# A change to a kernel

A Trainium2 kernel in Tile. Each change is traced through the code before it is run; then its result is given, and at the end why.

## The inputs

From the reference program:

~~~python
D_MODEL = 1024
BATCH = 1
SEQ = 512
DEPTH = 1
DEC_BATCH = 8
DEC_SEQ = 8
PAST_LEN = 4096
PAGE_SIZE = 128
N_HEADS = 8
QK_NOPE = 64
QK_ROPE = 32
QK_HEAD = QK_NOPE + QK_ROPE
V_HEAD = 64
Q_LORA = 384
KV_LORA = 256
ROPE_THETA = 10000.0
ATTN_SCALE = QK_HEAD ** -0.5
Q_BLOCK = 128
CONV_DIM = 512
CONV_WIDTH = 3
D_FF = int(math.ceil(8 * D_MODEL / 3 / 256)) * 256
ALPHA = (2.0 * DEPTH) ** 0.25
BETA = (8.0 * DEPTH) ** -0.25
LN_EPS = 1e-5
RMS_EPS = 1e-6
SPLITS = [Q_LORA, Q_LORA + KV_LORA, Q_LORA + KV_LORA + QK_ROPE, Q_LORA + KV_LORA + QK_ROPE + 3 * CONV_DIM]
N_IN = SPLITS[-1] + 2 * D_MODEL
kernel_name = 'hybrid_mla_shortconv_adaln_deepnorm_step'
_first_inputs = setup_inputs
_narrow_inputs = setup_inputs
~~~

The reference program's inputs, by name, type and shape:

~~~text
x_prompt: float32 [1, 512, 1024]
x_sample: float32 [8, 8, 1024]
cache_kv_latent: float32 [1, 320, 128, 256]
cache_k_rope: float32 [1, 320, 128, 32]
state_conv: float32 [1, 8, 2, 512]
page_table: int32 [8, 32]
c_prompt: float32 [1, 1024]
c_sample: float32 [8, 1024]
w_ada: float32 [1, 1024, 6144]
b_ada: float32 [1, 6144]
w_in: float32 [1, 1024, 4256]
q_norm_g: float32 [1, 384]
kv_norm_g: float32 [1, 256]
w_uq: float32 [1, 384, 768]
w_ukv: float32 [1, 256, 8, 128]
w_oa: float32 [1, 512, 1024]
conv_w: float32 [1, 3, 512]
w_oc: float32 [1, 512, 1024]
w_o: float32 [1, 1024, 1024]
ln1_g: float32 [1, 1024]
ln1_b: float32 [1, 1024]
w_ff1: float32 [1, 1024, 2816]
w_ff3: float32 [1, 1024, 2816]
w_ff2: float32 [1, 2816, 1024]
ln2_g: float32 [1, 1024]
ln2_b: float32 [1, 1024]
~~~

## The kernel

This version passes the check below. Parts that the changes do not touch are left out, as marked.

~~~python
# ... lines 1 to 3 stand in the diff
F32 = mybir.dt.float32
F32R = mybir.dt.float32r
I32 = mybir.dt.int32
AF = mybir.ActivationFunctionType
ALU = mybir.AluOpType
AX = mybir.AxisListType
PSUM = bass.MemoryType.PSUM
D = 1024
SEQ = 512
NB = 8
NT = 8
NS = NB * NT
T = SEQ + NS
HT = T // 2
PB = SEQ - HT
HEADS = 8
QL = 384
KVL = 256
CD = 512
DFF = 2816
KFF = DFF // 128
PAST = 4096
PAGE = 128
# ... lines 27 to 32 stand in the diff
LN_EPS = 1e-5
RMS_EPS = 1e-6
NEG = -1e30
MULT, ADD, SUB, MAX = ALU.mult, ALU.add, ALU.subtract, ALU.max
V_BADA, V_QG, V_KVG, V_CW, V_L1G, V_L1B, V_L2G, V_L2B, NV = 0, 48, 51, 53, 65, 73, 81, 89, 97
def build(tc, a):
    nc = tc.nc
    n_pool = a["page"].shape[0]
    mm = nc.tensor.matmul
    dma = nc.sync.dma_start
# ... lines 43 to 46 left out
    def tt(out, in0, in1, op, eng=None):
        (eng or v).tensor_tensor(out=out, in0=in0, in1=in1, op=op)
    def split(src, hi, lo, eng=None):
        act(hi, src)
        tt(lo, src, hi.bitcast(F32), SUB, eng)
    pools = []
    def pool(name, **kw):
        p = tc.tile_pool(name=name, bufs=1, reuse_waits="tile", **kw)
        t = p.__enter__()
        pools.append((p, t))
        return t
    def close(t):
        p, u = pools.pop([x[1] for x in pools].index(t))
        p.__exit__(None, None, None)
# ... lines 61 to 64 left out
        return psp.tile([128, 512], F32, tag="sc", bufs=3, name="sc")
    def ps_pv():
        return psp.tile([128, 512], F32, tag="pv", bufs=2, name="pv")
    base = pool("base")
    ident = base.tile([128, 128], F32, name="ident")
# ... lines 70 to 83 stand in the diff
            else:
                hi, lo = (wp[0].tile([128, step], F32R, tag=x, bufs=wp[1], name=x)[:, :m] for x in ("wh", "wl"))
            split(raw[:, :m], hi, lo, eng)
            out.append((hi, lo))
        return out
    def mm3(ps, wh, wl, xh, xl, start, stop):
        mm(ps, lhsT=wl, rhs=xh, start=start, stop=False)
        mm(ps, lhsT=wh, rhs=xl, start=False, stop=False)
        mm(ps, lhsT=wh, rhs=xh, start=False, stop=stop)
# ... lines 93 to 95 left out
    def gpart(pss, piece, xss, c0, ks, n):
        for ps, xs in zip(pss, xss):
            for i, k in enumerate(ks):
                c = slice(c0 + 128 * i, c0 + 128 * i + 128)
                mm3(ps[:, :HT], piece[0][:, c], piece[1][:, c], *xs[k], k == 0, k == n - 1)
    def gemm(pss, w, xss, k0=0):
        per, n = w[0][0].shape[1] // 128, len(xss[0])
        for q in range(0, n, per):
            gpart(pss, w[(k0 + q) // per], xss, (k0 + q) % per * 128, range(q, min(q + per, n)), n)
    def halves(t):
        return [(t[:, 0, k], t[:, 1, k]) for k in range(t.shape[2])]
    def bc8(ap):
        return ap.unsqueeze(2).to_broadcast([128, NB, NT])
    def s88(ap):
        return ap.rearrange("p (b t) -> p b t", t=NT)
    def rsqrt(p, vv, out):
        s = p.tile([128, HT], F32, tag="rs", bufs=1, name="rs")
        r = p.tile([128, HT], F32, tag="rr", bufs=1, name="rr")
        for f in (lambda: nc.scalar.preload_act_table_set("natural_log_exp_and_others"),
                  lambda: nc.scalar.activation(out=s, in_=vv, func=AF.Ln),
                  lambda: nc.scalar.activation(out=r, in_=s, func=AF.Exp, scale=-0.5)):
            tc.keep_in_program_order(f())
        tt(s, r, r, MULT)
        tt(s, s, vv, MULT)
        v.tensor_scalar(out=s, in0=s, scalar1=-0.5, scalar2=1.5, op0=MULT, op1=ADD)
        tt(out, r, s, MULT)
    def rms(p, ps, out, n):
        vv = p.tile([128, HT], F32, tag="rv", bufs=1, name="rv")
        v.tensor_scalar(out=vv, in0=ps, scalar1=D / n, scalar2=RMS_EPS, op0=MULT, op1=ADD)
        rsqrt(p, vv, out)
    OT = pool("ot", side="right")
    oTh = OT.tile([128, 4, T], F32R, name="oTh")
    oTl = OT.tile([128, 4, T], F32R, name="oTl")
    YP = pool("y", side="right")
    ytile = YP.tile([128, 2, 4, T], F32R, tag="y", bufs=1, name="yt")
    keep = pool("keep")
    qs2 = keep.tile([128, 2, HEADS, NS], F32, name="qs2")
    qsn, qsr = qs2[:, 0], qs2[:, 1]
    krn = keep.tile([128, NS], F32R, name="krn")
# ... lines 135 to 147 stand in the diff
        acc = (ps or ps_acc)()
        for k in range(8):
            wa = p.tile([128, 1024], F32, tag="wa", bufs=bufs, name="wa")
            dma(out=wa, in_=a["w_ada"][u, k])
# ... lines 152 to 158 stand in the diff
            nc.tensor.transpose(pt[:, 128 * q:128 * q + 128], adas[:, 128 * q:128 * q + 128], ident)
        bb = vec[:, V_BADA + 8 * u:V_BADA + 8 * u + 8].rearrange("p (j q) -> p j q", q=2)
        aa = ada[:, u].rearrange("p (j q) r -> p j q r", q=2)
        for q in range(2):
            tt(aa[:, :, q], pt[:, 128 * q:128 * q + 128].rearrange("p (j r) -> p j r", r=32)[:, :, 0:9],
               bb[:, :, q].unsqueeze(2).to_broadcast([128, 4, 9]), ADD)
        if u in (0, 1):
# ... lines 166 to 172 stand in the diff
    first = [[ps_acc(), ps_acc()], [ps_acc(), ps_sc()], [ps_sc(), ps_sc()]]
    for u in range(2):
        for i, _ in enumerate(ada_mm(u, XP, 6, ps_pv)):
            if u == 0 and i == 6:
                dma(out=vec, in_=a["vec"])
                dma(out=ident, in_=a["ident"])
                v.memset(ones, 1.0 / D)
            if i in (6, 7):
                k0 = 4 * u + 2 * (i - 6)
                dma(out=x[:, k0:k0 + 2], in_=a["xT"][:, k0:k0 + 2])
        w1 = [wload(a["w_in"][m][:, 512 * u:512 * u + 512], 512)[0] for m in range(3)]
        for k in range(4 * u, 4 * u + 4):
            sh, sc = ada[:, u, k % 4], ada[:, u, 4 + k % 4]
            hf = XP.tile([128, T], F32, tag="hf", bufs=2, name="hf")
            v.tensor_scalar(out=hf[:, :SEQ], in0=x[:, k, :SEQ], scalar1=sc[:, 0:1], scalar2=sh[:, 0:1],
                            op0=MULT, op1=ADD)
            tt(s88(hf[:, SEQ:]), s88(x[:, k, SEQ:]), bc8(sc[:, 1:9]), MULT, g)
            tt(s88(hf[:, SEQ:]), s88(hf[:, SEQ:]), bc8(sh[:, 1:9]), ADD, g)
            for t, lo in ((HA, 0), (HB, HT)):
                split(hf[:, lo:lo + HT], t[:, 0, k], t[:, 1, k])
# ... lines 193 to 206 stand in the diff
    A2a = pool("a2a")
    kvf = A2a.tile([128, 2, T], F32, name="kvf")
    rst = A2a.tile([128, T], F32, name="rst")
    krt = A2a.tile([128, T], F32, name="krt")
    kra = A2a.tile([128, T], F32, name="kra")
    krb = A2a.tile([128, T], F32, name="krb")
    krh = A2a.tile([128, T], F32R, name="krh")
    krl = A2a.tile([128, T], F32R, name="krl")
    MT = {"kv": (0, 2), "kr": (2, 1), "q": (3, 3), "conv": (6, 12), "gc": (18, 8), "ga": (26, 8)}
    def win(i):
        return wload(a["w_in"][i])
    def dense(w, fn):
        pss = [ps_acc(), ps_acc()]
        gemm(pss, w, hs)
        for h_ in range(2):
            fn(pss[h_][:, :HT], h_, slice(h_ * HT, h_ * HT + HT))
    sls = [slice(0, HT), slice(HT, T)]
    sq = [A2a.tile([128, T], F32, name=f"sq{i}") for i in range(2)]
    for c in range(2):
        for ps, sl in zip(first[c], sls):
            act(kvf[:, c, sl], ps[:, :HT])
            act(sq[c][:, sl], ps[:, :HT], AF.Square)
    for h_ in range(2):
        sl = slice(h_ * HT, h_ * HT + HT)
        tt(sq[0][:, sl], sq[0][:, sl], sq[1][:, sl], ADD)
        ps = ps_sc()
        mm(ps[:, :HT], lhsT=ones, rhs=sq[0][:, sl], start=True, stop=True)
# ... lines 234 to 237 left out
        dma(out=a["lat"][c], in_=kvf[:, c])
        split(kvf[:, c], ckh[:, c], ckl[:, c])
    dma(out=krt, in_=a["krtab"])
    dma(out=nm, in_=a["nm"])
    for ps, sl in zip(first[2], sls):
# ... lines 243 to 246 left out
    dma(out=a["krope"], in_=kra[0:32])
# ... lines 248 to 255 left out
    dma(out=qtab, in_=a["qtab"])
    qf3 = [A2a.tile([128, T], F32, tag="qf3", bufs=2, name="qf3") for c in range(3)]
    qsum = A2a.tile([128, T], F32, name="qsum")
    for c in range(3):
        qg = vec[:, V_QG + c:V_QG + c + 1]
        def ev(ps, h_, sl, c=c, qg=qg):
            s = qsum if c == 0 else sq[1]
            act(s[:, sl], ps, AF.Square)
            if c:
                tt(qsum[:, sl], qsum[:, sl], sq[1][:, sl], ADD, g)
            act(qf3[c][:, sl], ps, AF.Copy, scale=qg)
        dense(win(3 + c), ev)
        split(qf3[c], qlh[:, c], qll[:, c])
    for h_ in range(2):
        sl = slice(h_ * HT, h_ * HT + HT)
        ps = ps_sc()
        mm(ps[:, :HT], lhsT=ones, rhs=qsum[:, sl], start=True, stop=True)
        rms(A2a, ps[:, :HT], rst[:, sl], QL)
        for o in range(2):
            tt(qtab[:, o, sl], qtab[:, o, sl], rst[:, sl], MULT)
    wv = wload(a["w_uv"])
    for tb in range(4):
        ps = ps_sc()
        ts = slice(128 * tb, 128 * tb + 128)
        for c in range(2):
            mm(ps, lhsT=ckl[:, c, ts], rhs=wv[c][0], start=c == 0, stop=False)
            mm(ps, lhsT=ckh[:, c, ts], rhs=wv[c][1], start=False, stop=False)
            mm(ps, lhsT=ckh[:, c, ts], rhs=wv[c][0], start=False, stop=c == 1)
        act(vt[:, tb], ps)
    ps = ps_sc()
    for c in range(2):
# ... lines 287 to 296 stand in the diff
        c0 = MT["conv"][0] + 3 * i
        cs = CV.tile([128, T], F32, tag="cs", bufs=1, name="cs")
        up = CV.tile([128, 594], F32, tag="up", bufs=1, name="up")
        cy = CV.tile([128, 594], F32, tag="cy", bufs=1, name="cy")
        upS = up[:, 514:].rearrange("p (b t) -> p b t", t=NT + 2)
        cyS = cy[:, 514:].rearrange("p (b t) -> p b t", t=NT + 2)
        dense(win(c0), lambda ps, h_, sl: act(cs[:, sl], ps))
        yield 1
        g.memset(up[:, 0:2], 0.0)
        g.tensor_copy(out=upS[:, :, 0:2], in_=st[:, i])
        def ev(ps, h_, sl):
            if h_ == 0:
                tt(up[:, 2:2 + HT], ps, cs[:, sl], MULT)
            else:
                tt(up[:, 2 + HT:514], ps[:, :PB], cs[:, HT:SEQ], MULT)
                tt(upS[:, :, 2:], s88(ps[:, PB:]), s88(cs[:, SEQ:]), MULT)
        dense(win(c0 + 1), ev)
        g.tensor_copy(out=co[:, i, 0:2], in_=up[:, 512:514])
        g.tensor_copy(out=co[:, i, 2:18].rearrange("p (b t) -> p b t", t=2), in_=upS[:, :, NT:])
        wc = [vec[:, V_CW + 3 * i + k:V_CW + 3 * i + k + 1] for k in range(3)]
        v.tensor_scalar(out=cy[:, :592], in0=up[:, 0:592], scalar1=wc[0], scalar2=None, op0=MULT)
        for k in (1, 2):
            v.scalar_tensor_tensor(out=cy[:, :592], in0=up[:, k:592 + k], scalar=wc[k], in1=cy[:, :592],
                                   op0=MULT, op1=ADD)
        yield 1
        yf = cs
        def ev(ps, h_, sl):
            if h_ == 0:
                tt(yf[:, sl], ps, cy[:, sl], MULT)
            else:
                tt(yf[:, HT:SEQ], ps[:, :PB], cy[:, HT:SEQ], MULT)
                tt(s88(yf[:, SEQ:]), s88(ps[:, PB:]), cyS[:, :, :NT], MULT)
        dense(win(c0 + 2), ev)
        split(yf, ytile[:, 0, i], ytile[:, 1, i])
        if i == 3:
            dma(out=a["conv"], in_=co)
        yield 1
    def fill_conv():
        for i in range(4):
            yield from conv_unit(i)
    gates = {}
    def fill_gates():
        gc = gates["gc"]
        for j in range(8):
            dense(win(MT["gc"][0] + j), lambda ps, h_, sl: act(gc[:, j, sl], ps))
            yield 1
        act(gc, gc, AF.Sigmoid)
        for j2 in range(4):
            w = wload(a["w_oc"][j2])
            for jj in range(2):
                j = 2 * j2 + jj
                pss = [ps_acc(), ps_acc()]
                gemm(pss, w, [[(ytile[:, 0, k, sl], ytile[:, 1, k, sl]) for k in range(4)] for sl in sls], 4 * jj)
                for ps, sl in zip(pss, sls):
                    tt(gc[:, j, sl], gc[:, j, sl], ps[:, :HT], MULT)
            yield 1
        ga = gates["ga"] = YP.tile([128, 8, T], F32, tag="y", bufs=1, name="ga")
        for j in range(8):
            dense(win(MT["ga"][0] + j), lambda ps, h_, sl: act(ga[:, j, sl], ps))
            yield 1
        act(ga, ga, AF.Sigmoid)
        yield 1
# ... lines 359 to 381 stand in the diff
        act(qsr[r2, h], qf[r2, SEQ:])
        return qhl
    offs = [0, 128, 384, 768]
    def prompt_units():
        for pr in range(4):
            ps = ps_sc()
            for c in range(2):
                ws = slice(128 * pr, 128 * pr + 128)
                mm3(ps, wukh[:, c, ws], wukl[:, c, ws], ckh[:, c, :SEQ], ckl[:, c, :SEQ], c == 0, c == 1)
            for o in range(2):
                r = slice(64 * o, 64 * o + 64)
                split(ps[r], kts[o][r, 0], kts[o][r, 1])
            Ss = []
            for o in range(2):
                q = q_unit(2 * pr + o)
                kt = kts[o]
                yield 1
                S = A2b.tile([128, 1280], F32, tag="S", bufs=2, name="S")
                Ss.append(S)
                sm = A2b.tile([128, 4, 4], F32, tag="sm", bufs=2, name="sm")
                for i in range(4):
                    n = 128 * (i + 1)
                    ps = ps_sc()
                    qs = slice(128 * i, 128 * i + 128)
                    mm3(ps[:, :n], q[:, 0, qs], q[:, 1, qs], kt[:, 0, :n], kt[:, 1, :n], True, True)
                    v.tensor_tensor_reduce(out=S[:, offs[i]:offs[i] + n], in0=ps[:, :n], in1=mask[:, SEQ - n:],
                                           scale=1.0, scalar=-3e38, op0=ADD, op1=MAX, accum_out=sm[:, 0, i:i + 1])
                v.tensor_scalar(out=sm[:, 1], in0=sm[:, 0], scalar1=-SCALE, scalar2=None, op0=MULT)
                for i in range(4):
                    sl = slice(offs[i], offs[i] + 128 * (i + 1))
                    act(S[:, sl], S[:, sl], AF.Exp, bias=sm[:, 1, i:i + 1], scale=SCALE, accum_out=sm[:, 2, i:i + 1])
                v.reciprocal(out=sm[:, 3], in_=sm[:, 2])
                for i in range(4):
                    sl = slice(offs[i], offs[i] + 128 * (i + 1))
                    v.tensor_scalar(out=S[:, sl], in0=S[:, sl], scalar1=sm[:, 3, i:i + 1], scalar2=None, op0=MULT)
                yield 1
            po = ps_pv()
            for kb in range(4):
                n = SEQ - 128 * kb
                pts = []
                for o in range(2):
                    pt = ps_sc()
                    for i in range(kb, 4):
                        nc.tensor.transpose(pt[:, 128 * (i - kb):128 * (i - kb) + 128],
                                            Ss[o][:, offs[i] + 128 * kb:offs[i] + 128 * kb + 128], ident)
                    pts.append(A2b.tile([128, SEQ], F32, tag="pt", bufs=4, name="pt"))
                    act(pts[o][:, :n], pt[:, :n])
                for o in range(2):
                    h = 2 * pr + o
                    mm(po[64 * o:64 * o + 64, 128 * kb:], lhsT=vt[:, kb, 64 * h:64 * h + 64], rhs=pts[o][:, :n],
# ... lines 432 to 457 stand in the diff
            qf_ = qr.rearrange("p i a e q -> p (i a) e q")
            zero = sel[:, :NS].unsqueeze(1).to_broadcast([128, 8, NS])
            act(qf_[64:128, :, 0], zero[64:128], scale=0.0)
            act(qf_[0:64, :, 1], zero[0:64], scale=0.0)
            ps = ps_sc()
            mm(ps, lhsT=sel, rhs=qsr, start=True, stop=True)
            for e in range(2):
                src = ps[64 * e:64 * e + 64].rearrange("p (h a e t) -> p e a h t", a=4, e=2, t=NT)[:, e]
                d = qr[64 * e:64 * e + 64].rearrange("p i a e (h t) -> p i e a h t", t=NT)[:, :, e]
                act(d[:, 0], src)
                tt(d[:, 1], src, d[:, 0].bitcast(F32), SUB)
            for c in range(2):
                ps = ps_sc()
                for k in range(4):
                    (wh, wl), w0 = wk[k // 2], 256 * (k % 2) + 128 * c
                    hh = slice(2 * k, 2 * k + 2)
# ... lines 474 to 501 stand in the diff
            n = NS if new else GK
            if new:
                smt[pa] = A3.tile([128, 8, NG + 1], F32, tag="sm", bufs=2, name="sm")
                kx = krn
            else:
                krh = A3.tile([128, GK], F32R, tag="krh", bufs=1, name="krh")
                kx = A3.tile([128, GK], F32R, tag="krx", bufs=2, name="krx")
                act(krh, pages["kr"])
                v.scalar_tensor_tensor(out=kx, in0=krh.bitcast(F32), scalar=nm, in1=pages["kr"], op0=MULT, op1=ADD)
            for c in range(2):
                for e in range(2):
                    rhs = cns[:, c] if new else pages[e][:, :, 128 * c:128 * c + 128]
                    mm(ps[rows(e), :n], lhsT=qa[:, c, 2 * pa + e], rhs=rhs, start=c == 0, stop=False)
            for i in (1, 0):
                mm(ps[:, :n], lhsT=qr[:, i, pa].rearrange("p e q -> p (e q)"), rhs=kx, start=False, stop=i == 0)
            return ps
        def values(pa, gg, ps, pages):
            sm = smt[pa]
            mx, gm, nb, ls, ll, cx = [sm[:, i] for i in range(6)]
            g0, g1 = slice(gg, gg + 1), slice(gg + 1, gg + 2)
            new = gg < 0
            k, np_, nj = (NS, NS, 1) if new else (GK, 128, GP)
            S = A3.tile([128, GK], F32, tag="S", bufs=2, name="S")
            if new:
                v.tensor_tensor_reduce(out=S[:, :NS], in0=ps[:, :NS], in1=smask[:, pa], scale=1.0, scalar=-3e38,
                                       op0=ADD, op1=MAX, accum_out=mx[:, g1])
            else:
                v.reduce_max(out=gm[:, g1], in_=ps, axis=AX.X)
                tt(mx[:, g1], mx[:, g0], gm[:, g1], MAX)
            v.tensor_scalar(out=nb[:, g1], in0=mx[:, g1], scalar1=-SCALE, scalar2=None, op0=MULT)
            act(S[:, :k], (S if new else ps)[:, :k], AF.Exp, bias=nb[:, g1], scale=SCALE,
                accum_out=(ll if new else ls)[:, g1])
            pt = ps_sc()
            for j in range(nj):
                nc.tensor.transpose(pt[:np_, 128 * j:128 * j + 128], S[:, np_ * j:np_ * j + np_], ident)
            pT = A3.tile([128, GP, 2, NS], F32, tag="pT", bufs=2, name="pT")
            src = pt[:np_, :128 * nj].rearrange("p (j e q) -> p j e q", j=nj, e=2)
            act(pT[:np_, :nj], src)
            pv = ps_pv()
            for j in range(nj):
                for e in range(2):
                    rhs = cn if new else pages[e][:, j, 256:]
                    mm(pv[rows(e), :KVL], lhsT=pT[:np_, j, e], rhs=rhs, start=j == 0, stop=j == nj - 1)
            if new:
                acct[pa] = A3.tile([128, KVL], F32, tag="acc", bufs=2, name="acc")
                act(acct[pa], pv[:, :KVL])
                return
            act(cx[:, g1], mx[:, g0], AF.Exp, bias=nb[:, g1], scale=SCALE)
            v.scalar_tensor_tensor(out=ll[:, g1], in0=ll[:, g0], scalar=cx[:, g1], in1=ls[:, g1], op0=MULT, op1=ADD)
            acc = acct[pa]
            v.scalar_tensor_tensor(out=acc, in0=acc, scalar=cx[:, g1], in1=pv[:, :KVL], op0=MULT, op1=ADD)
            if gg < NG - 1:
                return
            v.reciprocal(out=sm[:, 7, 0:1], in_=ll[:, NG:NG + 1])
            v.tensor_scalar(out=acc, in0=acc, scalar1=sm[:, 7, 0:1], scalar2=None, op0=MULT)
            pt = ps_sc()
            for c in range(2):
                nc.tensor.transpose(pt[:, 128 * c:128 * c + 128], acc[:, 128 * c:128 * c + 128], ident)
# ... lines 560 to 578 stand in the diff
                ws = slice(128 * pr, 128 * pr + 128)
                hh = slice(8 * c + 2 * pr, 8 * c + 2 * pr + 2)
                mm3(ps[:, 128 * pr:128 * pr + 128], wv[c][0][:, ws], wv[c][1][:, ws], olh[:, hh], oll[:, hh], c == 0, c == 1)
# ... lines 582 to 596 stand in the diff
    def woa(j, eng=None):
        return wload(a["w_oa"][j // 2][:, 512 * (j % 2):512 * (j % 2) + 512], 512, eng=eng)
# ... lines 599 to 606 stand in the diff
            for _ in range(3):
                next(ad, None)
# ... lines 609 to 638 stand in the diff
    xr = XB.tile([128, 8, T], F32, name="xr")
    rst1 = XB.tile([128, T], F32, name="rst1")
    l1 = XB.tile([128, 2, 8], F32, name="l1")
    WO = pool("wo")
    LN = pool("ln")
    for k in range(0, 8, 2):
        dma(out=xr[:, k:k + 2], in_=a["xT"][:, k:k + 2])
        act(xr[:, k:k + 2], xr[:, k:k + 2], AF.Copy, scale=ALPHA)
    def residual(ps, j, h_, gate):
        sl = slice(h_ * HT, h_ * HT + HT)
        if h_ == 0:
            v.scalar_tensor_tensor(out=xr[:, j, sl], in0=ps, scalar=gate[:, 0:1], in1=xr[:, j, sl], op0=MULT, op1=ADD)
        else:
            v.scalar_tensor_tensor(out=xr[:, j, HT:SEQ], in0=ps[:, :PB], scalar=gate[:, 0:1], in1=xr[:, j, HT:SEQ],
                                   op0=MULT, op1=ADD)
# ... lines 654 to 659 stand in the diff
            self.h_, self.j0 = h_, j0
            self.d = [xr[:, j, self.sl] for j in range(8)]
        def scratch(self, tag, bufs=1):
            return LN.tile([128, HT], F32, tag=tag, bufs=bufs, name=tag)
        def rows(self, product, gate):
            d, j0 = self.d, self.j0
            ssum = self.scratch("ssum")
            for j in range(j0):
# ... lines 668 to 675 stand in the diff
                tt(d[j], d[j], mu, SUB, g if j in (1, 3) else v)
            qs = self.scratch("qs")
            act(qs, d[0], AF.Square)
            for j in (2, 1, 4, 3, 5)[:j0 - 1]:
                sq_ = self.scratch("sq", 2)
                act(sq_, d[j], AF.Square)
# ... lines 682 to 693 stand in the diff
            self.p1, self.p2 = p1, p2
        def finish(self, rst, fn, first=None):
            dl, d2, vv = [self.scratch(t) for t in ("dl", "mu", "ssum")]
            act(d2, self.p1[:, :HT], AF.Square)
            act(dl, self.p1[:, :HT])
            v.scalar_tensor_tensor(out=vv, in0=self.p2[:, :HT], scalar=LN_EPS, in1=d2, op0=ADD, op1=SUB)
# ... lines 700 to 706 left out
    act(l1, vec[:, V_L1G:V_L1G + 16].rearrange("p (i j) -> p i j", i=2), AF.Copy, scale=ALPHA)
    gs = LN.tile([128, 8, 9], F32, tag="gs", bufs=1, name="gs")
    bs = LN.tile([128, 8, 9], F32, tag="bs", bufs=1, name="bs")
    def bc9(c):
        return vec[:, c:c + 8].unsqueeze(2).to_broadcast([128, 8, 9])
# ... lines 712 to 723 stand in the diff
        H2 = htile()
        n = Norm(h_, 5)
        n.rows(product, ada[:, 2])
        if h_ == 0:
# ... lines 728 to 738 stand in the diff
        rst = rst1[:, n.sl]
        def mod(j, sl, d, h_=h_, H2=H2, rst=rst):
            hf = LN.tile([128, HT], F32, tag="mf", bufs=2, name="hf2")
            m = PB if h_ else HT
            f, hi, lo = hf[:, :m], H2[:, 0, j, :m], H2[:, 1, j, :m]
            v.scalar_tensor_tensor(out=f, in0=d[:, :m], scalar=gs[:, j, 0:1], in1=rst[:, :m], op0=MULT, op1=MULT)
            act(hi, f, AF.Identity, bias=bs[:, j, 0:1])
            v.scalar_tensor_tensor(out=lo, in0=f, scalar=bs[:, j, 0:1], in1=hi.bitcast(F32), op0=ADD, op1=SUB)
        def samples(rst=rst, H2=H2):
            f = LN.tile([128, 8, NS], F32, tag="mfs", bufs=1, name="mfs")
            f4 = f.rearrange("p j (b t) -> p j b t", t=NT)
            tt(f, xr[:, :, SEQ:], rst[:, PB:].unsqueeze(1).to_broadcast([128, 8, NS]), MULT)
            for c, op in ((gs, MULT), (bs, ADD)):
                tt(f4, f4, c[:, :, 1:9].unsqueeze(3).to_broadcast([128, 8, NB, NT]), op)
            split(f, H2[:, 0, :, PB:], H2[:, 1, :, PB:])
        n.finish(rst, mod, samples if h_ else None)
        h2.append(halves(H2))
    close(LN)
    close(WO)
    LN = L2
    FP = pool("f")
    lent = place[NG2 - 8:]
    place = place[:-8] + [FP.tile([128, T], F32R, name=f"f{i}") for i in range(2 * KFF - NG2)] + lent
    fhl = [(place[2 * j], place[2 * j + 1]) for j in range(KFF)]
    def ff(j, h_, w1, w3):
        sl = slice(h_ * HT, h_ * HT + HT)
        p1 = ps_acc()
        gemm([p1], w1, [h2[h_]])
        p3 = ps_sc()
        gemm([p3], w3, [h2[h_]])
        s = LN.tile([128, HT], F32, tag="mf", bufs=3, name="s")
# ... lines 770 to 772 left out
    def wlent(src):
        out = []
        raw = wp[0].tile([128, 1024], F32, tag="wr", bufs=2, name="wr")
        dma(out=raw, in_=src)
# ... lines 777 to 796 left out
        def tile(self, shape, dt, tag, bufs, name):
            i = self.n.get(tag, 0)
            self.n[tag] = i + 1
            k = self.names.index(tag + str(i % bufs) if bufs > 1 else tag)
            return lnt[:, k // 8, k % 8, :shape[1]]
    LN = Scratch()
    for h_ in range(2):
        sl = slice(h_ * HT, h_ * HT + HT)
        def product(j, sl=sl):
            ps = ps_acc()
            for k0 in (0, 8, 16):
                kn = min(8, KFF - k0)
                (wh, wl), = wload(a["w_ff2"][j][:, k0 * 128:(k0 + kn) * 128], kn * 128)
                for k in range(kn):
                    c = slice(k * 128, k * 128 + 128)
                    f = fhl[k0 + k]
                    mm3(ps[:, :HT], wh[:, c], wl[:, c], f[0][:, sl], f[1][:, sl], k0 + k == 0, k0 + k == KFF - 1)
            return ps[:, :HT]
# ... lines 815 to 824 left out
def rope_consts():
# ... lines 826 to 832 left out
    qtab = np.stack([np.concatenate([one, cos, sin], 0), np.concatenate([cos, sin, one], 0)], 1)
# ... lines 834 to 843 left out
def pack(i):
# ... lines 845 to 854 left out
    r["w_ada"] = np.stack([wa[:, o].reshape(8, 128, 1024) for o in order])
    w = i["w_in"][0]
    o = np.cumsum([0, QL, KVL, 32, CD, CD, CD, D, D])
# ... lines 858 to 860 left out
    for n in range(4):
        for t in (wc, wvc, wb):
            conv.append(t[:, 128 * n:128 * n + 128])
    r["w_in"] = mtiles(np.concatenate([wkv, sw, sw, wkr, wkr, wq] + conv + [wgc, wga], 1))
    wu = i["w_uq"][0].reshape(QL, HEADS, 96)
    hs = []
    for h in range(HEADS):
        n, rp = wu[:, h, :64], wu[:, h, 64:]
        s = np.concatenate([rp[:, 16:], rp[:, :16]], 1)
        hs.append(np.concatenate([n, rp, s] if h % 2 == 0 else [rp, s, n], 1))
    r["w_uq"] = mtiles(np.concatenate(hs, 1))
    wk, wv = i["w_ukv"][0][..., :64], i["w_ukv"][0][..., 64:]
    r["w_uk"] = wk.reshape(2, 128, 512).transpose(1, 0, 2)
    r["w_uv"] = wv.reshape(2, 128, 512).transpose(1, 0, 2).reshape(128, 1024)
    r["w_ukT"] = wk.reshape(KVL, 4, 2, 64).transpose(2, 3, 1, 0).reshape(128, 1024)
    r["w_oa"], r["w_oc"] = pairs(mtiles(i["w_oa"][0])), pairs(mtiles(i["w_oc"][0]))
    r["w_o"] = mtiles(i["w_o"][0])
    r["w_ff1"], r["w_ff3"], r["w_ff2"] = mtiles(i["w_ff1"][0]), mtiles(i["w_ff3"][0]), mtiles(i["w_ff2"][0])
    r["vec"] = np.concatenate(
        [cols(ba[o]) for o in order] + [cols(i["q_norm_g"][0]), cols(i["kv_norm_g"][0])]
        + [i["conv_w"][0].reshape(3, 4, 128).transpose(2, 1, 0).reshape(128, 12)]
        + [cols(i[n][0]) for n in ("ln1_g", "ln1_b", "ln2_g", "ln2_b")], 1)
    r["state"] = i["state_conv"][0].reshape(NB, 2, 4, 128).transpose(3, 2, 0, 1)
    ck = i["cache_kv_latent"][0]
    ct = ck.reshape(-1, PAGE, 2, 128).transpose(0, 3, 2, 1).reshape(-1, 128, 256)
# ... lines 886 to 892 stand in the diff
    p = np.arange(128)
    r["sel"] = (p[:, None] % 32 == p[None, :] % 32).astype(np.float32)
    r["nm"] = np.where(p % 64 < 32, 0.0, -1.0).astype(np.float32)[:, None]
    r["qtab"], r["krtab"] = rope_consts()
    m = np.zeros((128, SEQ), np.float32)
    m[:, SEQ - 128:][p[None, :] > p[:, None]] = NEG
    r["mask"] = m
    kb, kt_ = np.divmod(np.arange(NS), NT)
    sm = np.full((128, 4, NS), NEG, np.float32)
    for pa in range(4):
        ok = (kb[None, :] == 2 * pa + p[:, None] // 64) & (kt_[None, :] <= p[:, None] % NT)
        sm[:, pa][ok] = 0.0
    r["smask"] = sm
    return {k: np.ascontiguousarray(x) for k, x in r.items()}
OUTS = {"y": (128, 8, T), "lat": (2, 128, T), "krope": (32, T), "conv": (128, 4, 18)}
def unpack(o):
    y = o["y"].transpose(2, 1, 0).reshape(T, D)
    lat = o["lat"].reshape(KVL, T).T
    kr = o["krope"].T
    cv = o["conv"].transpose(2, 1, 0).reshape(18, CD)
    arr = np.ascontiguousarray
    return (arr(y[:SEQ].reshape(1, SEQ, D)), arr(y[SEQ:].reshape(NB, NT, D)),
            arr(lat[:SEQ].reshape(1, 1, SEQ, KVL)), arr(kr[:SEQ].reshape(1, 1, SEQ, 32)),
            arr(cv[:2].reshape(1, 1, 2, CD)),
            arr(lat[SEQ:].reshape(1, NB, NT, KVL)), arr(kr[SEQ:].reshape(1, NB, NT, 32)),
            arr(cv[2:].reshape(1, NB, 2, CD)))
def kernel(**inputs):
    import concourse.bacc as bacc
    import concourse.tile as tile
    from concourse.bass_utils import run_bass_kernel_spmd as run
# ... lines 923 to 933 left out
~~~

## The check

Each version is built for the chip and then run in the instruction-level simulator with its race detector on. The run must end, and the outputs must be finite and agree with the reference within bounds. A version can fail by a data race, a semaphore race, a deadlock, NaN or inf, wrong values, a read of memory that it has not written, or a refusal by the build. The simulator fills memory that was never written with NaN and refuses most reads of bytes that still belong to an earlier tile. Tile gives a tile its slot at its first write; tiles of one tag take their slots in the order in which the code first writes them, while other ready work may be reordered; a deadlock over slots is found when the kernel is built.

## Change 1, to the kernel above

~~~diff
--- before.py
+++ after.py
@@ -1,3 +1,4 @@
+import itertools
 import numpy as np
 import concourse.bass as bass
 from concourse import mybir
@@ -27,6 +28,7 @@
 NPAGES = PAST // PAGE
 GP = 4
 NG = NPAGES // GP
+NRAW, AHEAD, NG2, PF, P3 = 7, 2, 12, 2,0
 GK = GP * PAGE
 ALPHA = 2.0 ** 0.25
 SCALE = 96.0 ** -0.5
@@ -70,14 +72,14 @@
     ones = base.tile([128, 128], F32, name="ones")
     vec = base.tile([128, NV], F32, name="vec")
     ada = base.tile([128, 6, 8, 9], F32, name="ada")
-    wp = [pool("w", side="right"), 3, 512]
+    wp = [pool("w", side="right"), 3, 512, 3]
     def wload(src, n=1024, hl=None, tag="", to=None, eng=None):
         out, step = [], wp[2]
         if hl:
             to = [hl[0].tile([128, 1024], F32R, tag=x + tag, bufs=hl[1], name=x) for x in ("wh", "wl")]
         for c in range(0, n, step):
             m = min(step, n - c)
-            raw = wp[0].tile([128, step], F32, tag="wr", bufs=2, name="wr")
+            raw = wp[0].tile([128, step], F32, tag="wr", bufs=wp[3], name="wr")
             dma(out=raw[:, :m], in_=src[:, c:c + m])
             if to:
                 hi, lo = (t[:, c:c + m] for t in to)
@@ -135,13 +137,17 @@
     cn = keep.tile([NS, KVL], F32, name="cn")
     cns = keep.tile([128, 2, NS], F32, name="cns")
     nm = keep.tile([128, 1], F32, name="nm")
+    ptab = keep.tile([4 * NG, 2 * GP], I32, name="ptab")
+    idx = keep.tile([128, 4 * NPAGES], I32, name="idx")
+    lane = keep.tile([128, 1], I32, name="lane")
+    sel = keep.tile([128, 128], F32, name="sel")
     CV = pool("conv", side="right")
     st = CV.tile([128, 4, NB, 2], F32, name="st")
     co = CV.tile([128, 4, 18], F32, name="co")
     sil = CV.tile([128, 8, 32], F32, name="sil")
-    csb = CV.tile([128, 8, 32], F32, name="csb")
     adas = CV.tile([128, 256], F32, name="adas")
     XP = pool("x")
+    csb = XP.tile([128, 8, 32], F32, name="csb")
     dma(out=csb, in_=a["cT_vec"])
     act(sil, csb, AF.Silu)
     def ada_mm(u, p, bufs, ps=None):
@@ -152,7 +158,7 @@
             for j in range(4):
                 mm(acc[32 * j:32 * j + 32, :256], lhsT=sil[:, k], rhs=wa[:, 256 * j:256 * j + 256],
                    start=k == 0, stop=k == 7)
-            yield
+            yield 1
         act(adas, acc[:, :256])
         pt = (ps or ps_sc)()
         for q in range(2):
@@ -166,7 +172,7 @@
             v.tensor_scalar(out=ada[:, u, 4:8], in0=ada[:, u, 4:8], scalar1=1.0, scalar2=None, op0=ADD)
         if u == 4:
             v.tensor_scalar(out=ada[:, u], in0=ada[:, u], scalar1=1.0, scalar2=None, op0=ADD)
-        yield
+        yield 1
     x = XP.tile([128, 8, T], F32, name="x")
     HA, HB = htile(), htile()
     hs = (halves(HA), halves(HB))
@@ -193,14 +199,15 @@
         for m in range(3):
             gpart(first[m], w1[m], hs, 0, range(4 * u, 4 * u + 4), 8)
     close(XP)
+    E = pool("e", side="right")
+    qtab = E.tile([128, 2, T], F32, name="qtab")
+    ckh = E.tile([128, 2, T], F32R, name="ckh")
+    ckl = E.tile([128, 2, T], F32R, name="ckl")
+    qlh = E.tile([128, 3, T], F32R, name="qlh")
+    qll = E.tile([128, 3, T], F32R, name="qll")
+    wukh = E.tile([128, 2, 512], F32R, name="wukh")
+    wukl = E.tile([128, 2, 512], F32R, name="wukl")
     A2 = pool("a2")
-    qtab = A2.tile([128, 2, T], F32, name="qtab")
-    ckh = A2.tile([128, 2, T], F32R, name="ckh")
-    ckl = A2.tile([128, 2, T], F32R, name="ckl")
-    qlh = A2.tile([128, 3, T], F32R, name="qlh")
-    qll = A2.tile([128, 3, T], F32R, name="qll")
-    wukh = A2.tile([128, 2, 512], F32R, name="wukh")
-    wukl = A2.tile([128, 2, 512], F32R, name="wukl")
     mask = A2.tile([128, SEQ], F32, name="mask")
     vt = A2.tile([128, 4, HEADS * 64], F32, name="vt")
     kts = [A2.tile([128, 2, SEQ], F32R, name=f"kt{o}") for o in range(2)]
@@ -287,10 +294,16 @@
         nc.tensor.transpose(ps[:NS, 128 * c:128 * c + 128], kvf[:, c, SEQ:], ident)
     act(cn, ps[:NS, :KVL])
     for c in range(2):
-        wukr = wp[0].tile([128, 512], F32, tag="wr", bufs=2, name="wr")
+        wukr = wp[0].tile([128, 512], F32, tag="wr", bufs=wp[3], name="wr")
         dma(out=wukr, in_=a["w_uk"][:, c])
         split(wukr, wukh[:, c], wukl[:, c])
+    dma(out=idx, in_=a["pages_b"])
+    dma(out=lane, in_=a["lane"])
+    dma(out=ptab, in_=a["pages"])
+    v.tensor_scalar(out=idx, in0=idx, scalar1=32, scalar2=None, op0=MULT)
+    tt(idx, idx, lane.to_broadcast([128, 4 * NPAGES]), ADD)
     dma(out=mask, in_=a["mask"])
+    dma(out=sel, in_=a["sel"])
     close(A2a)
     dma(out=st, in_=a["state"])
     def conv_unit(i):
@@ -359,23 +372,24 @@
     def fill_ada():
         for u in range(2, 6):
             yield from ada_mm(u, CV, 2)
+    E2 = pool("e2", side="right")
     A2b = pool("a2b")
     g.memset(qsn, 0.0)
     g.memset(qsr, 0.0)
     def q_unit(h):
         o = h % 2
-        raw = A2b.tile([128, QL], F32, tag="wqr", bufs=2, name="wqr")
-        hi = A2b.tile([128, QL], F32R, tag="wqh", bufs=2, name="wqh")
-        lo = A2b.tile([128, QL], F32R, tag="wql", bufs=2, name="wql")
+        raw = E2.tile([128, QL], F32, tag="wqr", bufs=2, name="wqr")
+        hi = E2.tile([128, QL], F32R, tag="wqh", bufs=2, name="wqh")
+        lo = E2.tile([128, QL], F32R, tag="wql", bufs=2, name="wql")
         dma(out=raw, in_=a["w_uq"][h])
         split(raw, hi, lo)
-        qf = A2b.tile([128, T], F32, tag="qf", bufs=1, name="qf")
+        qf = E2.tile([128, T], F32, tag="qf", bufs=1, name="qf")
         for h_ in range(2):
             sl = slice(h_ * HT, h_ * HT + HT)
             ps = ps_sc()
             gemm([ps], [(hi, lo)], [[(qlh[:, k, sl], qll[:, k, sl]) for k in range(3)]])
             tt(qf[:, sl], ps[:, :HT], qtab[:, o, sl], MULT)
-        qhl = A2b.tile([128, 2, SEQ], F32R, tag="qhl", bufs=2, name="qhl")
+        qhl = E2.tile([128, 2, SEQ], F32R, tag="qhl", bufs=2, name="qhl")
         split(qf[:, :SEQ], qhl[:, 0], qhl[:, 1])
         r, r2 = slice(64 * o, 64 * o + 64), slice(64 - 64 * o, 128 - 64 * o)
         act(qsn[r, h], qf[r, SEQ:])
@@ -432,26 +446,36 @@
                        start=kb == 0, stop=kb == 3)
             split(po, oTh[:, pr, :SEQ], oTl[:, pr, :SEQ])
             yield 1
-    def sample_units(A3):
-        raws = [A3.tile([128, GP, 512], F32, tag="raw", bufs=NRAW, name="raw") for _ in range(2)]
+    ring = {"raw": (0, NRAW, 6), "kr": (0, 3, 2)}
+    def ring_tile(name, shape, dt=F32):
+        i, n, early = ring[name]
+        ring[name] = ((i + 1) % n, n, early)
+        return (RP if i < early else gates["a3"]).tile(shape, dt, tag=f"{name}{i}", bufs=1, name=name)
+    def load(pa, gg):
+        pages = {}
+        if gg < 0:
+            return pages
+        i = pa * NG + gg
+        _, vs = nc.values_load_multi_w_load_instructions(
+            ptab[i:i + 1, :], engines=[mybir.EngineType.SP], min_val=0, max_val=n_pool - 1,
+            skip_runtime_bounds_check_because="a page table holds indices of the pool")
+        for e in range(2):
+            raw = pages[e] = ring_tile("raw", [128, GP, 512])
+            for j in range(GP):
+                dma(out=raw[:, j], in_=a["page"][bass.ds(vs[GP * e + j], 1)].rearrange("a p d -> p (a d)"))
+        kr = pages["kr"] = ring_tile("kr", [128, GK])
+        for j in range(GP):
+            i = pa * NPAGES + GP * gg + j
+            g.indirect_dma_start(kr[:, 128 * j:128 * j + 128], None, a["krT"],
+                                 bass.IndirectOffsetOnAxis(ap=idx[:, i:i + 1], axis=0))
+        return pages
+    def sample_units(A3, pages):
         qa = A3.tile([128, 2, NB, NS], F32, name="qa")
         qr = A3.tile([128, 2, 4, 2, NS], F32R, name="qr")
         qsh = A3.tile([128, HEADS, NS], F32R, tag="S", bufs=2, name="qsh")
         qsl = A3.tile([128, HEADS, NS], F32R, tag="S", bufs=2, name="qsl")
-        sel = A3.tile([128, 128], F32, name="sel")
         smask = A3.tile([128, 4, NS], F32, name="smask")
-        ptab = A3.tile([1, 4 * NG * 2 * GP], I32, name="ptab")
-        idx = A3.tile([128, 4 * NPAGES], I32, name="idx")
-        lane = A3.tile([128, 1], I32, name="lane")
-        dma(out=idx, in_=a["pages_b"])
-        dma(out=lane, in_=a["lane"])
-        dma(out=ptab, in_=a["pages"])
-        v.tensor_scalar(out=idx, in0=idx, scalar1=32, scalar2=None, op0=MULT)
-        tt(idx, idx, lane.to_broadcast([128, 4 * NPAGES]), ADD)
-        units = [(pa, gg) for pa in range(4) for gg in range(-1, NG)]
         def prepare():
-            pages.extend(load(*u) for u in units[:AHEAD])
-            dma(out=sel, in_=a["sel"])
             dma(out=smask, in_=a["smask"])
             wk = wload(a["w_ukT"])
             split(qsn, qsh, qsl)
@@ -474,28 +498,9 @@
                     mm3(ps[:, 128 * k:128 * k + 128], wh[:, w0:w0 + 128], wl[:, w0:w0 + 128], qsh[:, hh], qsl[:, hh],
                         True, True)
                 act(qa[:, c].rearrange("p b (h t) -> p h b t", t=NT), ps.rearrange("p (h b t) -> p h b t", h=HEADS, t=NT))
-            yield
-        pages = []
+            yield 1
         def rows(e):
             return slice(64 * e, 64 * e + 64)
-        def load(pa, gg):
-            pages = {}
-            if gg < 0:
-                return pages
-            i = (pa * NG + gg) * 2 * GP
-            _, vs = nc.values_load_multi_w_load_instructions(
-                ptab[0:1, i:i + 2 * GP], engines=[mybir.EngineType.SP], min_val=0, max_val=n_pool - 1,
-                skip_runtime_bounds_check_because="a page table holds indices of the pool")
-            for e in range(2):
-                raw = pages[e] = raws.pop(0) if raws else A3.tile([128, GP, 512], F32, tag="raw", bufs=NRAW, name="raw")
-                for j in range(GP):
-                    dma(out=raw[:, j], in_=a["page"][bass.ds(vs[GP * e + j], 1)].rearrange("a p d -> p (a d)"))
-            kr = pages["kr"] = A3.tile([128, GK], F32, tag="kr", bufs=3, name="kr")
-            for j in range(GP):
-                i = pa * NPAGES + GP * gg + j
-                g.indirect_dma_start(kr[:, 128 * j:128 * j + 128], None, a["krT"],
-                                     bass.IndirectOffsetOnAxis(ap=idx[:, i:i + 1], axis=0))
-            return pages
         def scores(pa, gg, pages):
             ps = ps_sc()
             new = gg < 0
@@ -560,19 +565,26 @@
             for c in range(2):
                 act(qs2[:, c].rearrange("p h (a e t) -> p a e h t", a=4, e=2)[:, pa],
                     pt[:, 128 * c:128 * c + 128].rearrange("p (e h t) -> p e h t", e=2, t=NT))
+        def latent(ol2, p0, p1):
+            c = slice(2 * NT * p0, 2 * NT * p1)
+            for i in range(2):
+                split(qs2[:, i, :, c], ol2[:, 0, i, :, c], ol2[:, 1, i, :, c])
         smt, acct = {}, {}
         yield from prepare()
         nxt = scores(*units[0], pages[0])
         for i, u in enumerate(units):
-            if i + AHEAD < len(units):
+            if len(pages) <= i + AHEAD < len(units):
                 pages.append(load(*units[i + AHEAD]))
+            if i == len(units) - 1:
+                ol2 = ring_tile("raw", [128, 2, 2, HEADS, NS], F32R)
+                wv2 = ring_tile("raw", [128, 2, 1024], F32R)
+                wv = wload(a["w_uv"], to=(wv2[:, 0], wv2[:, 1]))
+                latent(ol2, 0, 3)
             cur, nxt = nxt, scores(*units[i + 1], pages[i + 1]) if i + 1 < len(units) else None
             values(*u, cur, pages[i])
             yield 1
-        ol2 = A3.tile([128, 2, 2 * HEADS, NS], F32R, tag="raw", bufs=NRAW, name="ol2")
-        olh, oll = ol2[:, 0], ol2[:, 1]
-        split(qs2.rearrange("p c h q -> p (c h) q"), olh, oll)
-        wv = wload(a["w_uv"])
+        latent(ol2, 3, 4)
+        olh, oll = (ol2[:, i].rearrange("p c h q -> p (c h) q") for i in range(2))
         ps = ps_sc()
         for pr in range(4):
             for c in range(2):
@@ -582,15 +594,13 @@
         src = ps.rearrange("p (a e q) -> p e a q", a=4, e=2)
         for e in range(2):
             split(src[rows(e), e], oTh[rows(e), :, SEQ:], oTl[rows(e), :, SEQ:])
-        yield
-    NRAW, AHEAD = 7, 2
-    NG2 = 12
-    M = []
-    def to_m(j, h_, w, p):
+        yield 1
+    M, wo = [], []
+    def to_m(j, h_, w, p, bufs=2):
         sl = slice(h_ * HT, h_ * HT + HT)
         ps = ps_acc()
         gemm([ps], w, [[(oTh[:, k, sl], oTl[:, k, sl]) for k in range(4)]])
-        mf = p.tile([128, HT], F32, tag="mf", bufs=2, name="mf")
+        mf = p.tile([128, HT], F32, tag="mf", bufs=bufs, name="mf")
         tt(mf, gates["ga"][:, j, sl], ps[:, :HT], MULT)
         tt(mf, mf, gates["gc"][:, j, sl], ADD)
         split(mf, M[h_][:, 0, j], M[h_][:, 1, j])
@@ -599,8 +609,9 @@
     def fill_oa():
         M.append(htile())
         for j in range(8):
-            to_m(j, 0, woa(j), gates["a3"])
+            to_m(j, 0, woa(j), gates["a3"], 1)
             yield 0.25
+        wo.append(wload(a["w_o"][0]))
     def fill_ca():
         ad = fill_ada()
         for _ in fill_conv():
@@ -609,30 +620,39 @@
             yield 1
         for _ in ad:
             pass
-    def fillers():
-        yield from fill_ca()
-        close(CV)
-        gates["pool"] = pool("gc", side="right")
-        gates["gc"] = gates["pool"].tile([128, 8, T], F32, name="gct")
-        yield from fill_gates()
-        yield from fill_oa()
     def merge(s, f, nf, ns):
-        done = 0
-        for i, _ in enumerate(s):
-            while done * ns < (i + 1) * nf:
+        done, i = 0, 0
+        while i < ns and next(s, None) is not None:
+            i += 1
+            while done * ns < i * nf:
                 u = next(f, None)
                 if u is None:
                     break
                 done += u
-    F = fillers()
-    merge(prompt_units(), F, 14, 20)
-    close(A2b)
-    close(A2)
-    A3 = gates["a3"] = pool("a3")
+    S, F = prompt_units(), fill_ca()
+    merge(S, F, 12, 18)
+    for _ in F:
+        pass
+    close(E2)
+    close(E)
+    close(CV)
+    gates["pool"] = pool("gc", side="right")
+    gates["gc"] = gates["pool"].tile([128, 8, T], F32, name="gct")
+    RP = pool("raw", side="right")
+    F = itertools.chain(fill_gates(), fill_oa())
+    units = [(pa, gg) for pa in range(4) for gg in range(-1, NG)]
     with tc.manual_schedule(engines={mybir.EngineType.SP}):
-        merge(sample_units(A3), F, 21, 37)
+        for _ in range(PF):
+            next(F)
+        pages = [load(*u) for u in units[:3]]
+        merge(S, F, P3, 2)
+        close(A2b)
+        close(A2)
+        A3 = gates["a3"] = pool("a3")
+        merge(sample_units(A3, pages), F, 21 - PF - P3, 38)
         for _ in F:
             pass
+    close(RP)
     close(A3)
     close(keep)
     XB = pool("xb")
@@ -654,6 +674,7 @@
             sg = LN.tile([128, NS], F32, tag="sg", bufs=1, name="sg")
             tt(s88(sg), s88(ps[:, PB:]), bc8(gate[:, 1:9]), MULT)
             tt(xr[:, j, SEQ:], xr[:, j, SEQ:], sg, ADD)
+    last = tc.keep_in_program_order
     class Norm:
         def __init__(self, h_, j0):
             self.sl = slice(h_ * HT, h_ * HT + HT)
@@ -668,8 +689,9 @@
                 residual(product(j), j, self.h_, gate[:, j])
                 if j:
                     tt(ssum, ssum if j > 1 else d[0], d[j], ADD, g if j < j0 - 1 else v)
+            ahead = [product(j0)]
             ps = ps_sc()
-            mm(ps[:, :HT], lhsT=ones, rhs=ssum, start=True, stop=True)
+            last(mm(ps[:, :HT], lhsT=ones, rhs=ssum, start=True, stop=True))
             mu = self.scratch("mu")
             act(mu, ps[:, :HT], AF.Copy, scale=8.0 / j0)
             for j in (*range(j0, 8), *range(j0)):
@@ -682,12 +704,14 @@
                 tt(qs, qs, sq_, ADD, g if j == 1 else v)
             p1, p2 = ps_sc(), ps_sc()
             for j in range(j0, 8):
-                residual(product(j), j, self.h_, gate[:, j])
+                if j < 7:
+                    ahead.append(product(j + 1))
+                residual(ahead.pop(0), j, self.h_, gate[:, j])
                 sq_ = self.scratch("sq", 2)
                 act(sq_, d[j], AF.Square)
-                mm(p1[:, :HT], lhsT=ones, rhs=d[j], start=j == j0, stop=j == 7)
+                last(mm(p1[:, :HT], lhsT=ones, rhs=d[j], start=j == j0, stop=j == 7))
                 if j == 7:
-                    mm(p2[:, :HT], lhsT=ones, rhs=qs, start=True, stop=False)
+                    last(mm(p2[:, :HT], lhsT=ones, rhs=qs, start=True, stop=False))
                     mm(p2[:, :HT], lhsT=ones, rhs=sq_, start=False, stop=True)
                 else:
                     tt(qs, qs, sq_, ADD, g)
@@ -712,12 +736,12 @@
     tt(gs, ada[:, 4], bc9(V_L1G), MULT)
     tt(bs, ada[:, 4], bc9(V_L1B), MULT)
     tt(bs, bs, ada[:, 3], ADD)
-    wo = [wload(a["w_o"][j], hl=(WO, 8), tag="o") if j < 4 else None for j in range(8)]
+    wo += [wload(a["w_o"][j], hl=(WO, 7), tag="o") if j < 4 else None for j in range(1, 8)]
     h2 = []
     for h_ in range(2):
         def product(j, h_=h_):
             if wo[j] is None:
-                wo[j] = wload(a["w_o"][j], hl=(WO, 8), tag="o")
+                wo[j] = wload(a["w_o"][j], hl=(WO, 7), tag="o")
             ps = ps_acc()
             gemm([ps], wo[j], [halves(M[h_])])
             return ps[:, :HT]
@@ -728,11 +752,12 @@
             M.append(htile())
             for j in range(8):
                 to_m(j, 1, woa(j, g), LN)
+            wo[0] = wload(a["w_o"][0])
             close(gates["pool"])
             close(YP)
             close(OT)
             close(wp[0])
-            wp[:] = [pool("w2", side="right"), 4, 1024]
+            wp[:] = [pool("w2", side="right"), 4, 1024, 2]
             L2 = pool("ln2", side="right")
             FG = pool("g", side="right")
             place = [FG.tile([128, T], F32R, name=f"g{i}") for i in range(NG2)]
@@ -886,7 +911,7 @@
     r["page"] = np.concatenate([ct, ck], 2)
     r["krT"] = i["cache_k_rope"][0].transpose(0, 2, 1).reshape(-1, PAGE)
     pt = i["page_table"]
-    r["pages"] = pt.reshape(4, 2, NG, GP).transpose(0, 2, 1, 3).reshape(1, -1)
+    r["pages"] = pt.reshape(4, 2, NG, GP).transpose(0, 2, 1, 3).reshape(4 * NG, 2 * GP)
     r["pages_b"] = np.repeat(pt.reshape(4, 2, NPAGES).transpose(1, 0, 2).reshape(2, -1), 64, 0)
     r["lane"] = (np.arange(128, dtype=np.int32) % 32)[:, None]
     r["ident"] = np.eye(128, dtype=np.float32)
~~~

### Trace

1. Hunks in order.
- `import itertools`; constants `NRAW, AHEAD, NG2, PF, P3 = 7, 2, 12, 2,0` become module names.
- `wp` gains a fourth entry: three `wr` staging buffers instead of two.
- `ptab` ([32, 8]), `idx`, `lane`, `sel` move to `keep`; `csb` moves from `CV` to `XP`.
- Bare `yield` becomes `yield 1`.
- `qtab`, `ckh/l`, `qlh/l`, `wukh/l` move to a right-side pool `E`; the `q_unit` tiles, `qhl` included, move to right-side `E2`.
- Page tables are loaded and `idx` computed earlier.
- `ring_tile` replaces the `raw` and `kr` tags by `raw0..6`, `kr0..2`, six and two of them in `RP`.
- `load` leaves `sample_units`; `latent` splits the final `qs2` split; `wv` goes into a ring tile.
- Driver: 18 prompt units, closes, then `gc`, `RP`, three loads, the last prompt units, then samples.
- `Norm.rows` computes products one ahead and pins some matmuls; `wo[0]` is loaded early, `WO` has 7 buffers, and `wo[0]` is reloaded before `wp` closes.
- `pages` is packed as [32, 8].

2. Iteration counts. `prompt_units` yields five times per pair: q, S, q, S, output; 20 in total. `merge(S, F, 12, 18)` stops with call 18, which is `q_unit(7)` and its first yield. Calls 19 and 20 remain and `merge(S, F, P3, 2)` takes both; with `nf` = 0 its inner loop never runs. `sample_units` yields 1 + 36 + 1 = 38, which is the new `ns`. The test `next(s, None) is not None` needs true values, and every printed yield now gives 1 or 0.25. Nothing is cut off.

3. Does call 19 use something already closed? `q = q_unit(2 * pr + o)` holds head 7's `qhl`, from `E2`; `close(E2)` precedes call 19, whose `mm3(ps[:, :n], q[:, 0, qs], ...)` reads it. In between, `load` traces DMAs into `raw0..raw3`. `CV` is about 17.9 KB, `E` 35840 bytes, `E2` 19712; `gc` takes 18432 and `RP` 53248, so `RP` reaches into the former `E2`. The bytes therefore can be the same. In Tile a release is an instruction per tile that depends on all accessors of that tile, generated after tracing. Call 19's reads count among those accessors, so a `raw` write into these bytes waits for them.

4. Does that wait close a cycle? SP is in program order: two `win` loads, then register loads and `raw` DMAs. The `raw` DMAs may wait for PE's call 19. Call 19 needs `kts`, `mask`, `qhl`, `S`, `sm` and `sc` banks. `mask` is loaded before the manual section and head 7's weights in call 18. No SP instruction after the `raw` loads feeds call 19, nor call 20, which uses `vt`, `ident` and `pt`. The chain ends; no deadlock. `E`'s last readers are in `q_unit(7)` and the fourth `wukh` use, and `CV`'s in the drained `F`: both traced before the closes.

5. The second read after a close: `wo[0] = wload(a["w_o"][0])` is followed by `close(wp[0])`, and `product(0)` of `h_ = 1` reads it. The same rule covers it: the release waits for those matmuls, and the new `w2` tiles wait for the release. The matmuls need `M[1]`, made by `to_m` from `OT`, `gc` and `YP`, none of which depends on `w2`.

6. Space at the prompt peak, bytes per partition (two `htile` slots assumed, their lines are left out): base 3168, w 6144 + 12288 = 18432, OT 18432, YP 18432, keep 7008, CV 17888, E 35840, E2 19712, A2 18432, A2b 18560, halves 36864. Sum 212768, against about 208 KiB (about 212,800). It fits, but only just, on the printed tiles.

7. Space later. With `RP`: base, keep, halves, w, OT, YP, gc, RP = 174016; A2 + A2b make 211008. A3: qa 4096, qr 4096, S 4096, smask 1024, raw6 8192, kr2 2048, krh 2048, krx 4096, sm 576, pT 4096, acc 2048, mf 1152 = 37568, total 211584. Both fit; `mf` with one buffer and `WO` with 7 reduce pressure. Closes follow the stack on each side: E2, E, CV right; A2b, A2 left; RP, A3, keep.

8. Ring. The first three loads are units -1, 0, 1: `raw0..3`, `kr0`, `kr1`, all in `RP`, before `A3` exists. At i = 0, `3 <= 2` is false; at i = 1, `3 <= 3` loads unit 3 into `raw4`, `raw5`, `kr2`, and `gates["a3"]` is set by then. In mid-run the load for i + 2 takes over tiles seven back, which belong to unit i - 1 or earlier, whose `values` is already traced. Three `kr` tiles cover i, i + 1, i + 2. SP does not wait on its own later work.

9. End of samples. There are 64 raws, so `ol2` gets `raw1` and `wv2` `raw2`, replacing raws 57 and 58, of the page units numbered 28 and 29; the last is 31, so their readers are traced. Both are 8192 bytes. `latent(ol2, 0, 3)` reads columns 0..47 of `qs2`; `values` writes pa at 16·pa, and pa 0 to 2 are finished. `latent(ol2, 3, 4)` covers 48..63 after the last `values`. `wv[c][0]` is a 512-wide slice, as used.

10. Page table. `reshape(4 * NG, 2 * GP)` gives row pa·8 + gg, and `i = pa * NG + gg` reads `ptab[i:i + 1, :]`, eight values: `vs[GP * e + j]` keeps the old order. The read is by SP's sequencer, from another partition; the Trainium skill does not say anything against it. `idx` is scaled in `keep` before the first indirect DMA, and `sel` is filled before `zero` and the `lhsT=sel` matmul.

11. Does `ahead` run out of banks or lock PE? Two products live at once. `first` takes three `acc` tiles, three `sc`, and two `pv` are declared, which makes eight banks, so `acc` has three. The pinned `ssum` matmul stands after `product(j0)`, which needs `wo[5]`, `M[h_]` and an `acc` bank; the residuals that free banks do not need the pinned matmul. For FF2, product j + 1 takes `wh` tiles freed by product j. `p1` and `p2` keep their own banks, so no `start` clears another group; by the Trainium skill's PSUM page, a start clears only its own bank's bits.

12. `wo[0]` from `fill_oa`: two of three `wh` slots stay taken; later `wload`s with `to` or `hl` use only `wr`. The next user, `woa(j, g)`, comes after `product(0)`, and the reload follows. `wo +=` adds seven entries, so `wo[j]` aligns, and `WO` holds j = 1..7.

13. Weighing. No wrong index, missing write or cycle appears. The riskiest access is call 19's read of `qhl` after `close(E2)`, with `raw` loads traced before it; it closes by the release that depends on every accessor. What remains uncertain is that rule for a read traced after the close, and the narrow margin. The forecast is a pass.

Verdict before the run: it passes the check (chance of passing: 70 in 100).

### Result

The version passed the check.

## Why change 1 passed

A near version read memory that it had not written, or went out of bounds:

~~~text
RuntimeError: Attempt to read data for sbuf tensor oTh_74 (id: 10) accessed memory that's partially uninitialized
~~~

From that version to this one (the hunks that bear on the fault; 11 others are left out):

~~~diff
--- before.py
+++ after.py
@@ -499,5 +499,5 @@
                         True, True)
                 act(qa[:, c].rearrange("p b (h t) -> p h b t", t=NT), ps.rearrange("p (h b t) -> p h b t", h=HEADS, t=NT))
-            yield
+            yield 1
         def rows(e):
             return slice(64 * e, 64 * e + 64)
@@ -643,10 +643,12 @@
     units = [(pa, gg) for pa in range(4) for gg in range(-1, NG)]
     with tc.manual_schedule(engines={mybir.EngineType.SP}):
+        for _ in range(PF):
+            next(F)
         pages = [load(*u) for u in units[:3]]
-        merge(S, F, 3, 3)
+        merge(S, F, P3, 2)
         close(A2b)
         close(A2)
         A3 = gates["a3"] = pool("a3")
-        merge(sample_units(A3, pages), F, 20, 37)
+        merge(sample_units(A3, pages), F, 21 - PF - P3, 38)
         for _ in F:
             pass
~~~

The weak spot is the rewritten `merge`: `while i < ns and next(s, None) is not None`. It takes a bare `yield`, which delivers None, for the end of the generator. `ns` also caps the number of calls. This rule comes from the code.

Here `prepare` ends in `yield 1` and `ns` is 38. `sample_units` yields 1 + 36 + 1 = 38 times, so its last call reaches `split(src[rows(e), e], oTh[rows(e), :, SEQ:], oTl[rows(e), :, SEQ:])`. That writes the sample columns 512 to 575.

The near version had a bare `yield` in `prepare` and `37` in the call. The printed lines that differ do not touch `merge`; the 11 hunks left out are said not to bear on the fault, so its test is taken to be the same. `merge` stopped after `prepare`: no page group ran and that split was never traced. Changing the yield alone would not have been enough: 37 calls end at the yield of the last unit, before the split (that mix was not run).

The message names `oTh_74` as partially uninitialized. The likely reader is `to_m` with `h_` = 1, whose slice 288 to 575 takes in the missing columns. `h_` = 0 reads only 0 to 287.

On a chip. No chip run of this version is shown, and a pass in the simulator leaves that open.

The trace in hindsight. The forecast was right. Step 2 decided it: 38 yields, `ns` 38, nothing bare left. False step 2: "needs true values"; the test is `is not None`, so 0 would also continue. False step 11: "the residuals that free banks do not need the pinned matmul" holds only for j < j0; from j0 on, `residual` reads rows from which `mu`, made from that matmul, was subtracted. Step 13 names the `qhl` read after `close(E2)` as riskiest; the near version broke at step 2's place. The sums in steps 6 and 7 recount to 212768 and 211584. Steps 6 and 11 rest on left-out `htile` and `ps_acc` lines. The pass settles, for the simulator, the `qhl` doubt of step 13 and that the pools fit; it does not confirm how narrow the margin is.

To carry over. When a driver ends a generator on a None or on a call count, check every yield it can meet for a bare `yield`, and count that the last call runs the code after the final loop.
